# A change to a kernel

A Trainium2 kernel in Tile. Each change is traced through the code before it is run; then its result is given, and at the end why.

## The inputs

From the reference program:

~~~python
D_MODEL = 2048
BATCH = 1
SEQ = 256
DEPTH = 1
DEC_BATCH = 8
DEC_SEQ = 4
PAST_LEN = 2048
PAGE_SIZE = 128
D_RNN = D_MODEL // 2
RNN_BLOCKS = 16
RNN_BW = D_RNN // RNN_BLOCKS
CONV_W = 4
LRU_C = 8.0
D_GMLP = D_MODEL // 2
CHUNK = 128
GMLP_GROUPS = 8
GMLP_GW = D_GMLP // GMLP_GROUPS
D_FF = 5632
ALPHA = (2.0 * DEPTH) ** 0.25
BETA = (8.0 * DEPTH) ** -0.25
LN_EPS = 1e-5
N_MOD = 9
IN_COLS = 2 * D_RNN + 2 * D_GMLP + 2 * D_MODEL
kernel_name = "hybrid_rglru_chunkgmlp_macaron_decode_step"
_drawn_inputs = setup_inputs
def setup_inputs(seed: int = 0) -> dict:
    key = jax.random.key(seed)
    ks = jax.random.split(key, 32)
    f32 = jnp.float32
    L = DEPTH
    def nrm(k, shape, scale):
        return jax.random.normal(k, shape, f32) * scale
    a8 = jax.random.uniform(ks[20], (L, D_RNN), f32, 0.9, 0.999)
    a = a8 ** (1.0 / LRU_C)
    lam = jnp.log(a) - jnp.log1p(-a)
    return {
        'x_prompt': nrm(ks[0], (BATCH, SEQ, D_MODEL), 1.0),
        'x_sample': nrm(ks[1], (DEC_BATCH, DEC_SEQ, D_MODEL), 1.0),
        'state_conv': nrm(ks[2], (L, DEC_BATCH, CONV_W - 1, D_RNN), 1.0),
        'state_h': nrm(ks[3], (L, DEC_BATCH, D_RNN), 0.5),
        'c_prompt': nrm(ks[4], (BATCH, D_MODEL), 1.0),
        'c_sample': nrm(ks[5], (DEC_BATCH, D_MODEL), 1.0),
        'w_ada': nrm(ks[6], (L, D_MODEL, N_MOD * D_MODEL), 0.5 * D_MODEL ** -0.5),
        'b_ada': nrm(ks[7], (L, N_MOD * D_MODEL), 0.02),
        'ffn1_w_gu': nrm(ks[8], (L, D_MODEL, 2 * D_FF), D_MODEL ** -0.5),
        'ffn1_w_down': nrm(ks[9], (L, D_FF, D_MODEL), BETA * D_FF ** -0.5),
        'ffn2_w_gu': nrm(ks[10], (L, D_MODEL, 2 * D_FF), D_MODEL ** -0.5),
        'ffn2_w_down': nrm(ks[11], (L, D_FF, D_MODEL), BETA * D_FF ** -0.5),
        'w_in': nrm(ks[12], (L, D_MODEL, IN_COLS), D_MODEL ** -0.5),
        'conv_w': nrm(ks[13], (L, CONV_W, D_RNN), CONV_W ** -0.5),
        'conv_b': nrm(ks[14], (L, D_RNN), 0.02),
        'lru_wa': nrm(ks[15], (L, RNN_BLOCKS, RNN_BW, RNN_BW), RNN_BW ** -0.5),
        'lru_ba': nrm(ks[16], (L, D_RNN), 0.02),
        'lru_wx': nrm(ks[17], (L, RNN_BLOCKS, RNN_BW, RNN_BW), RNN_BW ** -0.5),
        'lru_bx': nrm(ks[18], (L, D_RNN), 0.02),
        'lru_lambda': lam,
        'gmlp_ln_g': 1.0 + nrm(ks[21], (L, D_GMLP), 0.02),
        'gmlp_ln_b': nrm(ks[22], (L, D_GMLP), 0.02),
        'gmlp_ws': nrm(ks[23], (L, GMLP_GROUPS, CHUNK, CHUNK), CHUNK ** -0.5),
        'gmlp_bs': 1.0 + nrm(ks[24], (L, GMLP_GROUPS, CHUNK), 0.1),
        'w_pa': nrm(ks[25], (L, D_RNN, D_MODEL), D_RNN ** -0.5),
        'w_pb': nrm(ks[26], (L, D_GMLP, D_MODEL), D_GMLP ** -0.5),
        'w_out': nrm(ks[27], (L, D_MODEL, D_MODEL), BETA * D_MODEL ** -0.5),
        'ln_g': 1.0 + nrm(ks[28], (L, 3, D_MODEL), 0.02),
        'ln_b': nrm(ks[29], (L, 3, D_MODEL), 0.02),
    }
def setup_inputs(seed=0):
    import zlib
    import numpy as np
    out = dict(_drawn_inputs(seed))
    spreads = {}
    factors = {'lru_ba': 8.0, 'lru_bx': 7.461, 'gmlp_ln_g': 2.747, 'gmlp_ln_b': 2.827, 'gmlp_bs': 6.547}
    for name, (base, spread) in spreads.items():
        noise = np.random.default_rng([zlib.crc32(name.encode()), seed]).standard_normal(out[name].shape)
        drawn = base * np.exp(spread * noise) if base else spread * noise
        out[name] = __import__('jax').numpy.asarray(drawn.astype(out[name].dtype))
    for name, factor in factors.items():
        out[name] = (out[name] * factor).astype(out[name].dtype)
    return out
~~~

## The kernel

This version passes the check below.

~~~python
from contextlib import ExitStack
import numpy as np
import concourse.bass as bass
import concourse.tile as tile
from concourse import mybir
from concourse._compat import with_exitstack
from concourse.masks import make_identity
F32 = mybir.dt.float32
F32R = mybir.dt.float32r
AF = mybir.ActivationFunctionType
ALU = mybir.AluOpType
P = 128
D = 2048
KD = D // P
SEQ = 256
DB, DS = 8, 4
NS = DB * DS
T = SEQ + NS
DR = 1024
KR = DR // P
DFF = 5632
JF = DFF // P
JH = JF // 2
CW = 4
G = 8
CH = 128
NC = 1 + DB
NM = 9
CB = 8
ALPHA = 2.0 ** 0.25
EPS = 1e-5
LRU_C = 8.0
XP = SEQ + CW - 1
NXP = XP + DB * (DS + CW - 1)
TTS = ((0, 0, P, 0), (P, P, P, 0), (T - P, SEQ, NS, P - NS))
KFIRST = 3
def gu_order(first):
    order = []
    if first:
        for f, n in Ada.FIRST:
            order += [(k, a) for j in range(JH) for a in (j, JF + j) for k in range(f, f + n)]
    for half in range(1 if first else 0, 2):
        js = list(range(half * JH, (half + 1) * JH))
        groups = [js[:KFIRST]] + [[j] for j in js[KFIRST:]] if half == 0 else [[j] for j in js]
        for g in groups:
            accs = [a for j in g for a in (j, JF + j)]
            if len(g) > 1:
                order += [(k, a) for k in range(KD) for a in accs]
            else:
                order += [(k, a) for a in accs for k in range(KD)]
    return order
def down_order():
    return [(k, o) for half in range(2) for o in range(KD) for k in range(half * JH, (half + 1) * JH)]
XR, GR, GU, GV, GA, GB = 0, KR, 2 * KR, 3 * KR, 4 * KR, 4 * KR + KD
def in_order():
    order = [(k, XR + i) for k in range(KD) for i in range(2 * KFIRST)]
    rest = [XR + i for i in range(2 * KFIRST, KR)] + [GV + i for i in range(KR)] + [GR + i for i in range(KR)]
    rest += [GU + i for i in range(KR)]
    for m in range(KD):
        rest += [GA + m, GB + m]
    return order + [(k, o) for o in rest for k in range(KD)]
def ab_order():
    return [(k, o) for m in range(KD) for o in (m, KD + m) for k in range(KR)]
def out_order():
    return [(k, o) for half in range(2) for o in range(KD) for k in range(half * KR, (half + 1) * KR)]
def relay(w, order):
    k, n = w.shape
    v = w.reshape(k // P, P, n // P, P)
    idx = np.array(order)
    b = v[idx[:, 0], :, idx[:, 1], :]
    return np.ascontiguousarray(b.reshape(-1, CB, P, P).transpose(0, 2, 1, 3).reshape(-1, P, CB * P))
def cols(v):
    v = np.asarray(v)
    return np.ascontiguousarray(v.reshape(v.shape[:-1] + (-1, P)).transpose((v.ndim,) + tuple(range(v.ndim - 1)) + (v.ndim - 1,)))
class Ada:
    FIRST = ((0, 1), (1, 2), (3, 3), (6, 4), (10, 6))
    VECTORS = (2, 3, 4, 5, 6, 7, 8)
    def __init__(self, k):
        self.k = k
        self.pieces, self.vectors = 0, -1
        self.steps = self.run()
    @classmethod
    def groups(cls):
        out = []
        for f, n in cls.FIRST:
            if n < 3:
                out.append([[(0, f, n), (1, f, n)]])
            else:
                w = n if n < 5 else n // 2
                out.append([[(v, f + i, w)] for v in range(2) for i in range(0, n, w)])
        return out + [[[(v, 4 * j, 4)] for j in range(4)] for v in cls.VECTORS]
    @classmethod
    def units(cls, groups):
        ks = 4 // len(groups)
        return [[(i * ks + q, g) for g in range(len(groups)) for q in range(ks)] for i in range(KD // ks)]
    @classmethod
    def layout(cls, w):
        w = w.reshape(KD, P, NM * KD, P)
        out = {}
        for n, groups in enumerate(cls.groups()):
            cut = [np.concatenate([w[:, :, v * KD + t:v * KD + t + m] for v, t, m in g], axis=2) for g in groups]
            units = [np.stack([cut[g][k].reshape(P, -1) for k, g in u], axis=1) for u in cls.units(groups)]
            per = 512 // units[0].shape[2]
            out[f"w_ada{n}"] = np.stack([np.concatenate(units[i:i + per], axis=1) for i in range(0, len(units), per)])
        return out
    def product(self, n, groups):
        k, nc = self.k, self.k.nc
        dram = k.I[f"w_ada{n}"]
        units = self.units(groups)
        width = dram.shape[3]
        per = 512 // width
        ps = k.aux.tile([P, 512], F32, tag="aux", name=f"ada{n}")
        for i, u in enumerate(units):
            if i % per == 0:
                raw = k.wp.tile([P, 4 * per, width], F32, tag="ada", name=f"wa{n}_{i}", bufs=2)
                nc.sync.dma_start(raw, dram[i // per])
            for j, (kk, _) in enumerate(u):
                nc.tensor.matmul(ps[32 * j:32 * j + 32, :width], k.cT[:, kk, :], raw[:, 4 * (i % per) + j, :],
                                 start=(i == 0), stop=(i == len(units) - 1))
            if i < len(units) - 1:
                yield
        sb = k.tmp.tile([P, 512], F32, tag="adas", name=f"adas{n}", bufs=1)
        nc.scalar.copy(sb[:, :width], ps[:, :width])
        tp = k.aux.tile([P, 4, 4, 32], F32, tag="aux", name=f"adat{n}")
        for c in range(width // P):
            nc.tensor.transpose(tp[:, c, :, :].rearrange("p j n -> p (j n)"), sb[:, c * P:(c + 1) * P], k.ident)
        ks = 4 // len(groups)
        for g, parts in enumerate(groups):
            c = 0
            for v, t, m in parts:
                mod = k.mods[v][:, t:t + m, :]
                for q in range(ks):
                    other = mod if q else k.b_ada[:, v, t:t + m].unsqueeze(2).to_broadcast([P, m, NC])
                    nc.vector.tensor_tensor(mod, tp[:, c:c + m, g * ks + q, :NC], other, ALU.add)
                if v in (1, 4, 7):
                    nc.vector.tensor_scalar(mod, mod, 1.0, None, ALU.add)
                if v in (2, 8):
                    nc.vector.tensor_scalar(mod, mod, 0.5, None, ALU.mult)
                c += m
    def run(self):
        for n, groups in enumerate(self.groups()):
            yield from self.product(n, groups)
            if n < len(self.FIRST):
                self.pieces += 1
            else:
                self.vectors = self.VECTORS[n - len(self.FIRST)]
            yield
    def step(self):
        next(self.steps, None)
    def until_piece(self, n):
        while self.pieces < n:
            next(self.steps)
    def until(self, v):
        while self.vectors < v:
            next(self.steps)
class Stream:
    def __init__(self, k, name, dram):
        self.k, self.name, self.dram, self.i = k, name, dram, 0
    def next(self):
        k, nc = self.k, self.k.nc
        c, b = divmod(self.i, CB)
        if b == 0:
            k.tick()
            n = f"{self.name}{c}"
            first = k.tc.high_priority(offset=k.ahead)
            first.__enter__()
            raw = k.wp.tile([P, CB * P], F32, tag="raw", name=f"r_{n}", bufs=4)
            nc.sync.dma_start(raw, self.dram[c])
            self.wh = k.wp.tile([P, CB * P], F32R, tag="wh", name=f"h_{n}", bufs=3)
            self.wl = k.wp.tile([P, CB * P], F32R, tag="wl", name=f"l_{n}", bufs=3)
            i = nc.scalar.copy(self.wh, raw)
            if k.ahead < 30:
                k.tc.keep_in_program_order(i)
            nc.vector.tensor_tensor(self.wl, raw, self.wh.bitcast(F32), ALU.subtract)
            first.__exit__(None, None, None)
        self.i += 1
        s = slice(b * P, (b + 1) * P)
        return self.wh[:, s], self.wl[:, s]
class Kernel:
    def __init__(self, ctx, tc, I, O):
        self.tc, self.nc = tc, tc.nc
        self.I, self.O = I, O
        pool = lambda **kw: ctx.enter_context(tc.tile_pool(**kw))
        self.const = pool(name="const", bufs=1)
        self.wp = pool(name="wp", bufs=2)
        self.act = pool(name="act", bufs=1)
        self.tmp = pool(name="tmp", bufs=2)
        self.mm = pool(name="mm", bufs=6, space=bass.MemoryType.PSUM)
        self.aux = pool(name="aux", bufs=2, space=bass.MemoryType.PSUM)
        self.n = 0
        self.debt, self.rate = 0.0, 0.0
        self.ada = None
        self.ahead = 0
    def tick(self):
        self.debt += self.rate
        while self.debt >= 1.0:
            self.debt -= 1.0
            self.ada.step()
    def uid(self):
        self.n += 1
        return self.n
    def acc(self):
        return self.mm.tile([P, 512], F32, tag="mm", name=f"mm{self.uid()}")[:, :T]
    def tt(self, dtype=F32):
        return self.act.tile([P, T], dtype, tag="t", name=f"t{self.uid()}", bufs=48)
    def block(self, ps, st, x, first, last):
        nc = self.nc
        wh, wl = st.next()
        nc.tensor.matmul(ps, wh, x[0], start=first, stop=False)
        nc.tensor.matmul(ps, wh, x[1], start=False, stop=False)
        nc.tensor.matmul(ps, wl, x[0], start=False, stop=last)
    def gemm(self, ps, st, xs):
        for k, x in enumerate(xs):
            self.block(ps, st, x, k == 0, k == len(xs) - 1)
    def gemm_k_outer(self, accs, st, xs):
        for k, x in enumerate(xs):
            for ps in accs:
                self.block(ps, st, x, k == 0, k == len(xs) - 1)
    def split(self, x, new):
        nc = self.nc
        hi = new(F32R)
        lo = new(F32R)
        nc.scalar.copy(hi, x)
        nc.vector.tensor_tensor(lo, x, hi.bitcast(F32), ALU.subtract)
        return hi, lo
    @staticmethod
    def smp(ap):
        return ap.rearrange("p (b t) -> p b t", t=DS)
    @staticmethod
    def per(ap, n=DS):
        return ap.unsqueeze(2).to_broadcast([P, DB, n])
    def modulate(self, z, k, scale, shift):
        nc = self.nc
        u = self.tmp.tile([P, T], F32, tag="w", name=f"u32_{self.uid()}", bufs=4)
        us = self.smp(u[:, SEQ:])
        nc.gpsimd.tensor_tensor(us, self.smp(z[:, SEQ:]), self.per(scale[:, k, 1:]), ALU.mult)
        nc.gpsimd.tensor_tensor(us, us, self.per(shift[:, k, 1:]), ALU.add)
        nc.vector.tensor_scalar(u[:, :SEQ], z[:, :SEQ], scale[:, k, 0:1], shift[:, k, 0:1], ALU.mult, ALU.add)
        return self.split(u, lambda d: self.act.tile([P, T], d, tag="u", name=f"u{self.uid()}", bufs=2 * KD))
    def residual(self, o, ps, gate):
        nc = self.nc
        y = self.y
        t = self.tmp.tile([P, NS], F32, tag="rs", name=f"rs{self.uid()}", bufs=2)
        nc.vector.tensor_tensor(self.smp(t), self.smp(ps[:, SEQ:]), self.per(gate[:, o, 1:]), ALU.mult)
        nc.vector.scalar_tensor_tensor(y[:, o, :SEQ], ps[:, :SEQ], gate[:, o, 0:1], y[:, o, :SEQ], ALU.mult, ALU.add)
        nc.vector.tensor_tensor(y[:, o, SEQ:], y[:, o, SEQ:], t, ALU.add)
    def ln_begin(self):
        self.sum, self.sq, self.shift = self.tt(), self.tt(), None
    def ln_stats(self, o):
        nc, y = self.nc, self.y
        add = lambda out, a, b: nc.vector.tensor_tensor(out, a, b, ALU.add)
        if o < 3:
            if o:
                add(self.sum, y[:, 0, :] if o == 1 else self.sum, y[:, o, :])
            return
        if o == 3:
            add(self.sum, self.sum, y[:, o, :])
            ps = self.acc()
            nc.tensor.matmul(ps, self.ones, self.sum, start=True, stop=True)
            self.shift = self.tt()
            nc.scalar.mul(self.shift, ps, 4.0)
        for t in (range(4) if o == 3 else (o,)):
            d = y[:, t, :]
            nc.vector.tensor_tensor(d, d, self.shift, ALU.subtract)
            if t == 0:
                nc.scalar.activation(self.sq, d, AF.Square)
                continue
            q = self.tmp.tile([P, T], F32, tag="w", name=f"q{self.uid()}", bufs=4)
            nc.scalar.activation(q, d, AF.Square)
            add(self.sum, y[:, 0, :] if t == 1 else self.sum, d)
            add(self.sq, self.sq, q)
    def ln_end(self):
        nc = self.nc
        ps = self.acc()
        for c, x in enumerate((self.sum, self.sq)):
            for i, (s, _, _, _) in enumerate(TTS):
                nc.tensor.matmul(ps[:, 3 * c + i:3 * c + i + 1], x[:, s:s + P], self.ones[:, 0:1], start=True, stop=True)
        st = self.tmp.tile([P, 2, 3], F32, tag="mv", name=f"mv{self.uid()}", bufs=2)
        sq = self.tmp.tile([P, 3], F32, tag="msq", name=f"msq{self.uid()}", bufs=2)
        nc.vector.tensor_copy(st, ps[:, :6].rearrange("p (c i) -> p c i", c=2))
        nc.vector.tensor_tensor(sq, st[:, 0, :], st[:, 0, :], ALU.mult)
        nc.vector.tensor_tensor(sq, st[:, 1, :], sq, ALU.subtract)
        nc.vector.tensor_scalar(sq, sq, 0.0, EPS, ALU.max, ALU.add)
        nc.gpsimd.tensor_tensor(st[:, 1, :], sq, self.mhalf[:, :3], ALU.pow)
        out = []
        for c in range(2):
            ps = self.acc()
            for i, (_, d, n, s) in enumerate(TTS):
                nc.tensor.matmul(ps[:, d:d + n], st[:, c, i:i + 1].to_broadcast([P, P]), self.ident[:, s:s + n],
                                 start=True, stop=True)
            sb = self.tmp.tile([P, T], F32, tag="w", name=f"ln{self.uid()}", bufs=4)
            nc.scalar.copy(sb, ps)
            out.append((ps, sb))
        return out
    def inv_std(self, mv):
        nc = self.nc
        nc.vector.tensor_scalar(mv[:, :, 1], mv[:, :, 1], EPS, None, ALU.add)
        nc.gpsimd.tensor_tensor(mv[:, :, 1], mv[:, :, 1], self.mhalf[:, :mv.shape[1]], ALU.pow)
    def ln_apply(self, o, mean, rstd):
        nc = self.nc
        z = self.y[:, o, :]
        nc.vector.tensor_tensor(z, z, mean[o > 0], ALU.subtract)
        nc.vector.tensor_tensor(z, z, rstd[o > 0], ALU.mult)
        return z
    def ln_mod(self, which, sh, sc):
        nc = self.nc
        scale = self.tmp.tile([P, KD, NC], F32, tag="lsc", name=f"lsc{which}", bufs=1)
        shift = self.tmp.tile([P, KD, NC], F32, tag="lsh", name=f"lsh{which}", bufs=1)
        wide = lambda a: a.unsqueeze(2).to_broadcast([P, KD, NC])
        nc.vector.tensor_tensor(scale, self.mods[sc], wide(self.ln_g[:, which, :]), ALU.mult)
        nc.vector.tensor_tensor(shift, self.mods[sc], wide(self.ln_b[:, which, :]), ALU.mult)
        nc.vector.tensor_tensor(shift, shift, self.mods[sh], ALU.add)
        return scale, shift
    def ln_residual(self, o, which):
        self.nc.scalar.activation(self.y[:, o, :], self.y[:, o, :], AF.Identity,
                                  bias=self.ln_ab[:, which, o:o + 1], scale=self.ln_ag[:, which, o:o + 1])
    def ffn(self, name, us, gate):
        nc = self.nc
        gu = Stream(self, f"{name}g", self.I[f"{name}_gu"])
        dn = Stream(self, f"{name}d", self.I[f"{name}_down"])
        def glu(g, v):
            s = self.tmp.tile([P, T], F32, tag="w", name=f"silu{self.uid()}", bufs=4)
            nc.scalar.activation(s, g, AF.Silu)
            nc.vector.tensor_tensor(s, s, v, ALU.mult)
            return self.split(s, self.tt)
        for half in range(2):
            hs = []
            n = JH
            if half == 0 and us is None:
                hs = self.first_half(gu, glu)
                us = self.us
                n = 0
            elif half == 0:
                accs = [self.acc() for _ in range(2 * KFIRST)]
                self.gemm_k_outer(accs, gu, us)
                for j in range(KFIRST):
                    hs.append(glu(accs[2 * j], accs[2 * j + 1]))
                n -= KFIRST
            for _ in range(n):
                g = self.acc()
                self.gemm(g, gu, us)
                v = self.acc()
                self.gemm(v, gu, us)
                hs.append(glu(g, v))
            if half == 1:
                self.ln_begin()
            else:
                self.ada.until(8 if name == "f2" else 2)
            for o in range(KD):
                ps = self.acc()
                self.gemm(ps, dn, hs)
                self.residual(o, ps, gate)
                if half == 1:
                    self.ln_stats(o)
    def first_half(self, gu, glu):
        nc = self.nc
        self.us, hs = [], []
        part = {}
        pieces = Ada.FIRST
        for c, (f, n) in enumerate(pieces):
            self.ada.until_piece(c + 1)
            (nc.sync if c else nc.scalar).dma_start(self.y[:, f:f + n, :], self.I["x"][:, f:f + n, :])
            for k in range(f, f + n):
                self.us.append(self.modulate(self.y[:, k, :], k, self.mods[1], self.mods[0]))
            if c + 1 < len(pieces):
                steps = len(Ada.units(Ada.groups()[c + 1]))
                self.rate = steps / (0.8 * JH * 2 * n / CB)
            else:
                self.rate = 0.24
            for j in range(JH):
                done = []
                for q in range(2):
                    ps = self.acc()
                    self.gemm(ps, gu, self.us[f:f + n])
                    if c == 0:
                        part[j, q] = self.tt()
                        if q == 0:
                            nc.scalar.copy(part[j, q], ps)
                        else:
                            nc.vector.tensor_copy(part[j, q], ps)
                    else:
                        nc.vector.tensor_tensor(part[j, q], part[j, q], ps, ALU.add)
                self.ahead = min(400, self.ahead + 5)
                if c + 1 == len(pieces):
                    hs.append(glu(part[j, 0], part[j, 1]))
        for k in range(KD):
            nc.scalar.mul(self.y[:, k, :], self.y[:, k, :], ALPHA)
        self.load_params()
        return hs
    def load_consts(self):
        nc, c, I = self.nc, self.const, self.I
        self.ident = c.tile([P, P], F32, name="ident")
        make_identity(nc, self.ident)
        self.ones = c.tile([P, P], F32, name="ones")
        nc.gpsimd.memset(self.ones, 1.0 / D)
        self.mhalf = c.tile([P, 4], F32, name="mhalf")
        nc.gpsimd.memset(self.mhalf, -0.5)
        self.cT = c.tile([P, KD, 32], F32, name="cT")
        nc.scalar.dma_start(self.cT, I["c"])
        nc.scalar.activation(self.cT, self.cT, AF.Silu)
        self.b_ada = c.tile([P, NM, KD], F32, name="b_ada")
        nc.scalar.dma_start(self.b_ada, I["b_ada"])
        self.y = self.act.tile([P, KD, T], F32, name="y")
        self.mods = [c.tile([P, KD, NC], F32, name=f"mod{v}") for v in range(NM)]
    def load_params(self):
        nc, c, I = self.nc, self.const, self.I
        self.ln_g = c.tile([P, 3, KD], F32, name="ln_g")
        nc.gpsimd.dma_start(self.ln_g, I["ln_g"])
        self.ln_b = c.tile([P, 3, KD], F32, name="ln_b")
        nc.gpsimd.dma_start(self.ln_b, I["ln_b"])
        self.ln_ag = c.tile([P, 2, KD], F32, name="ln_ag")
        self.ln_ab = c.tile([P, 2, KD], F32, name="ln_ab")
        nc.vector.tensor_scalar(self.ln_ag, self.ln_g[:, :2, :], ALPHA, None, ALU.mult)
        nc.vector.tensor_scalar(self.ln_ab, self.ln_b[:, :2, :], ALPHA, None, ALU.mult)
        self.rp = c.tile([P, 8, KR], F32, name="rp")
        nc.gpsimd.dma_start(self.rp, I["rp"])
        self.stc = c.tile([P, KR, DB, CW - 1], F32, name="stc")
        nc.gpsimd.dma_start(self.stc, I["state_conv"])
        self.sth = c.tile([P, KR, DB], F32, name="sth")
        nc.gpsimd.dma_start(self.sth, I["state_h"])
        self.ncv = c.tile([P, KR, NC, CW - 1], F32, name="ncv")
        self.nh = c.tile([P, KR, NC], F32, name="nh")
    def decay(self):
        nc, c = self.nc, self.const
        lam = self.rp[:, 7, :]
        t = [c.tile([P, KR], F32, name=f"sp{i}") for i in range(4)]
        neg, ab, s, p = t
        self.tc.keep_in_program_order(nc.vector.tensor_scalar(neg, lam, -1.0, None, ALU.mult))
        nc.vector.tensor_tensor(ab, lam, neg, ALU.max)
        nc.scalar.activation(s, ab, AF.Exp, scale=-1.0)
        nc.vector.tensor_scalar(p, s, 2.0, None, ALU.add)
        nc.vector.reciprocal(p, p)
        nc.vector.tensor_tensor(s, s, p, ALU.mult)
        nc.vector.tensor_tensor(ab, s, s, ALU.mult)
        nc.vector.memset(p, 1.0 / 17)
        for n in (15, 13, 11, 9, 7, 5, 3, 1):
            nc.vector.tensor_tensor(p, p, ab, ALU.mult)
            nc.vector.tensor_scalar(p, p, 1.0 / n, None, ALU.add)
        nc.vector.tensor_tensor(p, p, s, ALU.mult)
        nc.vector.tensor_scalar(neg, neg, 0.0, None, ALU.max)
        nc.vector.scalar_tensor_tensor(p, p, 2.0, neg, ALU.mult, ALU.add)
        self.ls = c.tile([P, KR], F32, name="ls")
        nc.vector.tensor_scalar(self.ls, p, -LRU_C, None, ALU.mult)
    def conv(self, i, ps):
        nc = self.nc
        xp = self.tmp.tile([P, NXP], F32, tag="xp", name=f"xp{i}", bufs=2)
        xs = xp[:, XP:].rearrange("p (b t) -> p b t", b=DB)
        nc.gpsimd.memset(xp[:, :CW - 1], 0.0)
        nc.gpsimd.tensor_copy(xs[:, :, :CW - 1], self.stc[:, i])
        nc.scalar.copy(xp[:, CW - 1:XP], ps[:, :SEQ])
        nc.scalar.copy(xs[:, :, CW - 1:], self.smp(ps[:, SEQ:]))
        nc.gpsimd.tensor_copy(self.ncv[:, i, 0, :], xp[:, SEQ:XP])
        nc.gpsimd.tensor_copy(self.ncv[:, i, 1:, :], xs[:, :, DS:])
        xc = self.tt()
        for dst, src in ((xc[:, :SEQ], lambda k: xp[:, k:k + SEQ]), (self.smp(xc[:, SEQ:]), lambda k: xs[:, :, k:k + DS])):
            w = lambda k: self.rp[:, k, i:i + 1]
            nc.vector.tensor_scalar(dst, src(0), w(0), self.rp[:, 4, i:i + 1], ALU.mult, ALU.add)
            for k in range(1, CW):
                nc.vector.scalar_tensor_tensor(dst, src(k), w(k), dst, ALU.mult, ALU.add)
        return xc
    def gates(self, i, xc):
        nc = self.nc
        out = []
        for w, b in ((self.wa, 5), (self.wx, 6)):
            ps = self.aux.tile([P, 512], F32, tag="aux", name=f"gate{self.uid()}")[:, :T]
            nc.tensor.matmul(ps, w[:, i * P:(i + 1) * P], xc, start=True, stop=True)
            s = self.tt()
            nc.scalar.activation(s, ps, AF.Sigmoid, bias=self.rp[:, b, i:i + 1])
            out.append(s)
        return out
    def lru(self, xcs, rs, igs):
        nc = self.nc
        ths = []
        for i in range(KR):
            r = rs[i]
            nc.vector.tensor_scalar(r, r, self.ls[:, i:i + 1], None, ALU.mult)
        for i in range(KR):
            th = self.tt()
            nc.scalar.activation(th, rs[i], AF.Tanh, scale=-1.0)
            nc.scalar.activation(rs[i], rs[i], AF.Exp)
            ths.append(th)
        for i in range(KR):
            sq = self.tmp.tile([P, T], F32, tag="w", name=f"sq{i}", bufs=4)
            nc.vector.tensor_tensor(sq, rs[i], rs[i], ALU.mult)
            nc.vector.scalar_tensor_tensor(ths[i], sq, 1.0, ths[i], ALU.add, ALU.mult)
        for i in range(KR):
            nc.scalar.activation(ths[i], ths[i], AF.Sqrt)
        for i in range(KR):
            a, b, m = rs[i], igs[i], ths[i]
            nc.vector.memset(m[:, 0:1], 1.0)
            nc.vector.tensor_tensor(b, b, m, ALU.mult)
            nc.vector.tensor_tensor(b, b, xcs[i], ALU.mult)
            a0 = self.smp(a[:, SEQ:])[:, :, 0]
            b0 = self.smp(b[:, SEQ:])[:, :, 0]
            t = self.tmp.tile([P, DB], F32, tag="h0", name=f"h0_{i}", bufs=2)
            nc.vector.tensor_tensor(t, a0, self.sth[:, i], ALU.mult)
            nc.vector.tensor_tensor(b0, b0, t, ALU.add)
            nc.vector.memset(a0, 0.0)
            nc.vector.tensor_tensor_scan(m, a, b, 0.0, ALU.mult, ALU.add)
            nc.vector.tensor_copy(self.nh[:, i, 0:1], m[:, SEQ - 1:SEQ])
            nc.vector.tensor_copy(self.nh[:, i, 1:], self.smp(m[:, SEQ:])[:, :, DS - 1])
        return ths
    def big(self, name):
        return self.act.tile([P, 1024], F32, tag="big", name=name, bufs=4)
    def gmlp(self, gvs):
        nc, I = self.nc, self.I
        gam, bet = self.big("gam"), self.big("bet")
        nc.sync.dma_start(gam, I["gmlp_g"].partition_broadcast(P))
        nc.sync.dma_start(bet, I["gmlp_b"].partition_broadcast(P))
        wst = self.big("wst")
        nc.sync.dma_start(wst, I["ws"])
        w3 = wst.rearrange("p (g t) -> p g t", g=G)
        nc.gpsimd.affine_select(w3, w3, [[0, G], [1, CH]], ALU.is_ge, 0.0, base=0, channel_multiplier=-1)
        bst = self.big("bst")
        nc.sync.dma_start(bst, I["bs"].partition_broadcast(P))
        b3 = bst.rearrange("p (g t) -> p g t", g=G)
        wss = self.const.tile([P, G, NS], F32, name="wss")
        nc.scalar.dma_start(wss, I["ws_s"])
        nc.gpsimd.affine_select(wss, wss, [[0, G], [1, NS]], ALU.is_ge, 0.0, base=P - NS, channel_multiplier=-1)
        out = [self.tt() for _ in range(G)]
        for i, (src, dst, n, first) in enumerate(TTS):
            v = self.act.tile([P, DR], F32, tag="vtok", name=f"vtok{i}", bufs=1)
            st = self.tmp.tile([P, 1, 2, 6], F32, tag="gst", name=f"gst{i}", bufs=2)
            for h in range(2):
                tp = self.aux.tile([P, 4, P], F32, tag="aux", name=f"gvt{i}_{h}")
                for q in range(4):
                    nc.tensor.transpose(tp[:, q, :], gvs[4 * h + q][:, src:src + P], self.ident)
                nc.scalar.copy(v[:, 512 * h:512 * h + 512], tp.rearrange("p a b -> p (a b)"))
                nc.vector.bn_stats(st[:, 0, h, :], v[:, 512 * h:512 * h + 512])
            mv = self.tmp.tile([P, 1, 2], F32, tag="gmv", name=f"gmv{i}", bufs=2)
            nc.vector.bn_aggr(mv[:, 0, :], st[:, 0, :, :])
            self.inv_std(mv)
            nc.vector.tensor_scalar(v, v, mv[:, 0, 0:1], mv[:, 0, 1:2], ALU.subtract, ALU.mult)
            nc.vector.tensor_tensor(v, v, gam, ALU.mult)
            nc.vector.tensor_tensor(v, v, bet, ALU.add)
            if i == 2:
                nc.sync.dma_start(self.O["new_v"], v[first:first + n, :])
            for h in range(2):
                ps = self.aux.tile([P, 4, P], F32, tag="aux", name=f"gsp{i}_{h}")
                for q in range(4):
                    g = 4 * h + q
                    w = w3[:, g, :] if i < 2 else wss[:, g, :]
                    nc.tensor.matmul(ps[:, q, :n], v[:, g * P:(g + 1) * P], w, start=True, stop=True)
                for q in range(4):
                    g = 4 * h + q
                    if i < 2:
                        nc.vector.tensor_tensor(out[g][:, dst:dst + n], ps[:, q, :], b3[:, g, :], ALU.add)
                    else:
                        nc.vector.tensor_tensor(self.smp(out[g][:, dst:dst + n]), self.smp(ps[:, q, :n]),
                                                b3[:, g, :DS].unsqueeze(1).to_broadcast([P, DB, DS]), ALU.add)
        return out
    def mixing(self, us, gate):
        nc, I = self.nc, self.I
        win = Stream(self, "in", I["w_in"])
        wab = Stream(self, "ab", I["w_ab"])
        wo = Stream(self, "wo", I["w_out"])
        self.decay()
        self.wa, self.wx = self.big("wa"), self.big("wx")
        nc.sync.dma_start(self.wa, I["lru_wa"])
        nc.sync.dma_start(self.wx, I["lru_wx"])
        xcs, rs, igs = [], [], []
        def rnn(i, ps):
            xc = self.conv(i, ps)
            r, g = self.gates(i, xc)
            xcs.append(xc), rs.append(r), igs.append(g)
        accs = [self.acc() for _ in range(2 * KFIRST)]
        self.gemm_k_outer(accs, win, us)
        for i, ps in enumerate(accs):
            rnn(i, ps)
        for i in range(2 * KFIRST, KR):
            ps = self.acc()
            self.gemm(ps, win, us)
            rnn(i, ps)
        gvs = []
        for i in range(KR):
            ps = self.acc()
            self.gemm(ps, win, us)
            gv = self.tt()
            nc.scalar.copy(gv, ps)
            gvs.append(gv)
        hs = self.lru(xcs, rs, igs)
        nc.sync.dma_start(self.O["new_conv"], self.ncv)
        nc.sync.dma_start(self.O["new_h"], self.nh)
        sm = self.gmlp(gvs)
        As, Bs = [], []
        for i in range(KR):
            ps = self.acc()
            self.gemm(ps, win, us)
            s = self.tmp.tile([P, T], F32, tag="w", name=f"gelu{i}", bufs=4)
            nc.scalar.activation(s, ps, AF.Gelu_apprx_tanh)
            nc.vector.tensor_tensor(s, s, hs[i], ALU.mult)
            As.append(self.split(s, self.tt))
        for i in range(KR):
            ps = self.acc()
            self.gemm(ps, win, us)
            nc.vector.tensor_tensor(sm[i], sm[i], ps, ALU.mult)
            Bs.append(self.split(sm[i], self.tt))
        for half in range(2):
            ms = []
            for _ in range(KR):
                sg = []
                for q in range(2):
                    ps = self.acc()
                    self.gemm(ps, win, us)
                    s = self.tmp.tile([P, T], F32, tag="w", name=f"sg{self.uid()}", bufs=4)
                    nc.scalar.activation(s, ps, AF.Sigmoid)
                    sg.append(s)
                for q, xs in enumerate((As, Bs)):
                    ps = self.acc()
                    self.gemm(ps, wab, xs)
                    nc.vector.tensor_tensor(sg[q], sg[q], ps, ALU.mult)
                nc.vector.tensor_tensor(sg[0], sg[0], sg[1], ALU.add)
                ms.append(self.split(sg[0], self.tt))
            if half == 1:
                self.ln_begin()
            for o in range(KD):
                ps = self.acc()
                self.gemm(ps, wo, ms)
                self.residual(o, ps, gate)
                if half == 1:
                    self.ln_stats(o)
    def run(self):
        nc = self.nc
        self.load_consts()
        self.ada = Ada(self)
        m = self.mods
        self.ffn("f1", None, m[2])
        self.ada.until(4)
        for which in range(2):
            scale, shift = self.ln_mod(which, *((3, 4), (6, 7))[which])
            mean, rstd = self.ln_end()
            us = []
            for k in range(KD):
                z = self.ln_apply(k, mean, rstd)
                us.append(self.modulate(z, k, scale, shift))
                self.ln_residual(k, which)
            if which == 0:
                self.mixing(us, m[5])
                self.ada.until(7)
            else:
                self.ffn("f2", us, m[8])
        mean, rstd = self.ln_end()
        for k in range(KD):
            z = self.ln_apply(k, mean, rstd)
            nc.scalar.activation(z, z, AF.Identity, bias=self.ln_b[:, 2, k:k + 1], scale=self.ln_g[:, 2, k:k + 1])
            nc.sync.dma_start(self.O["y"][:, k, :], z)
@with_exitstack
def trunk_kernel(ctx: ExitStack, tc: tile.TileContext, I, O):
    Kernel(ctx, tc, I, O).run()
OUTS = {
    "y": (P, KD, T),
    "new_conv": (P, KR, NC, CW - 1),
    "new_h": (P, KR, NC),
    "new_v": (NS, DR),
}
def layout(x):
    x = {k: np.asarray(v) for k, v in x.items()}
    f = np.float32
    A = {}
    xt = np.concatenate([x["x_prompt"][0], x["x_sample"].reshape(NS, D)], axis=0)
    A["x"] = xt.T.reshape(KD, P, T).transpose(1, 0, 2)
    c = np.zeros((P, KD, 32), f)
    c[:, :, :NC] = np.concatenate([x["c_prompt"], x["c_sample"]], axis=0).T.reshape(KD, P, NC).transpose(1, 0, 2)
    A["c"] = c
    A.update(Ada.layout(x["w_ada"][0]))
    A["b_ada"] = x["b_ada"][0].reshape(NM, KD, P).transpose(2, 0, 1)
    A["ln_g"] = cols(x["ln_g"][0])
    A["ln_b"] = cols(x["ln_b"][0])
    A["rp"] = cols(np.concatenate([x["conv_w"][0], x["conv_b"], x["lru_ba"], x["lru_bx"], x["lru_lambda"]], axis=0))
    A["state_conv"] = x["state_conv"][0].reshape(DB, CW - 1, KR, P).transpose(3, 2, 0, 1)
    A["state_h"] = x["state_h"][0].reshape(DB, KR, P).transpose(2, 1, 0)
    for n in ("lru_wa", "lru_wx"):
        w = np.zeros((P, KR, P), f)
        for i in range(KR):
            for h in range(2):
                s = slice(64 * h, 64 * h + 64)
                w[s, i, s] = x[n][0, 2 * i + h]
        A[n] = w.reshape(P, KR * P)
    A["gmlp_g"] = x["gmlp_ln_g"][0]
    A["gmlp_b"] = x["gmlp_ln_b"][0]
    A["ws"] = x["gmlp_ws"][0].transpose(2, 0, 1).reshape(CH, G * CH)
    ws = np.zeros((P, G, NS), f)
    for b in range(DB):
        ws[P - NS + DS * b:P - NS + DS * (b + 1), :, DS * b:DS * (b + 1)] = x["gmlp_ws"][0, :, :DS, :DS].transpose(2, 0, 1)
    A["ws_s"] = ws
    A["bs"] = x["gmlp_bs"][0].reshape(-1)
    A["f1_gu"] = relay(x["ffn1_w_gu"][0], gu_order(True))
    A["f1_down"] = relay(x["ffn1_w_down"][0], down_order())
    A["f2_gu"] = relay(x["ffn2_w_gu"][0], gu_order(False))
    A["f2_down"] = relay(x["ffn2_w_down"][0], down_order())
    A["w_in"] = relay(x["w_in"][0], in_order())
    A["w_ab"] = relay(np.concatenate([x["w_pa"][0], x["w_pb"][0]], axis=1), ab_order())
    A["w_out"] = relay(x["w_out"][0], out_order())
    return {k: np.ascontiguousarray(v) for k, v in A.items()}
def unlay(r):
    y = r["y"].transpose(2, 1, 0).reshape(T, D)
    conv = r["new_conv"].transpose(2, 3, 1, 0).reshape(NC, CW - 1, DR)
    h = r["new_h"].transpose(2, 1, 0).reshape(NC, DR)
    c = np.ascontiguousarray
    return (
        c(y[:SEQ][None]),
        c(y[SEQ:].reshape(DB, DS, D)),
        c(conv[:1][None]),
        c(h[:1][None]),
        c(conv[1:][None]),
        c(h[1:][None]),
        c(r["new_v"].reshape(1, DB, DS, DR)),
    )
def kernel(**inputs):
    import concourse.bacc as bacc
    from concourse.bass_utils import run_bass_kernel_spmd
    arrays = layout(inputs)
    nc = bacc.Bacc("TRN2", target_bir_lowering=False, num_devices=1)
    I = {n: nc.dram_tensor(f"in_{n}_dram", a.shape, F32, kind="ExternalInput").ap() for n, a in arrays.items()}
    O = {n: nc.dram_tensor(f"out_{n}_dram", s, F32, kind="ExternalOutput").ap() for n, s in OUTS.items()}
    with tile.TileContext(nc) as tc:
        trunk_kernel(tc, I, O)
    r = run_bass_kernel_spmd(nc, [{f"in_{n}_dram": a for n, a in arrays.items()}], core_ids=[0])
    return unlay({n: r.results[0][f"out_{n}_dram"] for n in OUTS})
~~~

## The check

Each version is built for the chip and then run in the instruction-level simulator with its race detector on. The run must end, and the outputs must be finite and agree with the reference within bounds. A version can fail by a data race, a semaphore race, a deadlock, NaN or inf, wrong values, a read of memory that it has not written, or a refusal by the build. The simulator fills memory that was never written with NaN and refuses most reads of bytes that still belong to an earlier tile. Tile gives a tile its slot at its first write; tiles of one tag take their slots in the order in which the code first writes them, while other ready work may be reordered; a deadlock over slots is found when the kernel is built.

## Change 1, to the kernel above

~~~diff
--- before.py
+++ after.py
@@ -52,13 +52,13 @@
 def down_order():
     return [(k, o) for half in range(2) for o in range(KD) for k in range(half * JH, (half + 1) * JH)]
 XR, GR, GU, GV, GA, GB = 0, KR, 2 * KR, 3 * KR, 4 * KR, 4 * KR + KD
+IN_FIRST = [XR, XR + 1, GV, GV + 1, GV + 2, GV + 3]
 def in_order():
-    order = [(k, XR + i) for k in range(KD) for i in range(2 * KFIRST)]
-    rest = [XR + i for i in range(2 * KFIRST, KR)] + [GV + i for i in range(KR)] + [GR + i for i in range(KR)]
+    rest = [XR + i for i in range(2, KR)] + [GV + i for i in range(4, KR)] + [GR + i for i in range(KR)]
     rest += [GU + i for i in range(KR)]
     for m in range(KD):
         rest += [GA + m, GB + m]
-    return order + [(k, o) for o in rest for k in range(KD)]
+    return [(k, o) for k in range(KD) for o in IN_FIRST] + [(k, o) for o in rest for k in range(KD)]
 def ab_order():
     return [(k, o) for m in range(KD) for o in (m, KD + m) for k in range(KR)]
 def out_order():
@@ -326,6 +326,8 @@
         for half in range(2):
             hs = []
             n = JH
+            if half == 1 and name == "f1":
+                self.decay()
             if half == 0 and us is None:
                 hs = self.first_half(gu, glu)
                 us = self.us
@@ -440,7 +442,9 @@
         nc.vector.tensor_scalar(neg, neg, 0.0, None, ALU.max)
         nc.vector.scalar_tensor_tensor(p, p, 2.0, neg, ALU.mult, ALU.add)
         self.ls = c.tile([P, KR], F32, name="ls")
+        self.nls = c.tile([P, KR], F32, name="nls")
         nc.vector.tensor_scalar(self.ls, p, -LRU_C, None, ALU.mult)
+        nc.vector.tensor_scalar(self.nls, p, LRU_C, None, ALU.mult)
     def conv(self, i, ps):
         nc = self.nc
         xp = self.tmp.tile([P, NXP], F32, tag="xp", name=f"xp{i}", bufs=2)
@@ -463,46 +467,42 @@
         out = []
         for w, b in ((self.wa, 5), (self.wx, 6)):
             ps = self.aux.tile([P, 512], F32, tag="aux", name=f"gate{self.uid()}")[:, :T]
-            nc.tensor.matmul(ps, w[:, i * P:(i + 1) * P], xc, start=True, stop=True)
+            mm = nc.tensor.matmul(ps, w[:, i * P:(i + 1) * P], xc, start=True, stop=True)
+            self.tc.keep_in_program_order(mm)
             s = self.tt()
             nc.scalar.activation(s, ps, AF.Sigmoid, bias=self.rp[:, b, i:i + 1])
             out.append(s)
         return out
     def lru(self, xcs, rs, igs):
         nc = self.nc
-        ths = []
+        ths, sqs = [], []
         for i in range(KR):
-            r = rs[i]
-            nc.vector.tensor_scalar(r, r, self.ls[:, i:i + 1], None, ALU.mult)
-        for i in range(KR):
-            th = self.tt()
-            nc.scalar.activation(th, rs[i], AF.Tanh, scale=-1.0)
-            nc.scalar.activation(rs[i], rs[i], AF.Exp)
+            th, sq = self.tt(), self.tmp.tile([P, T], F32, tag="w", name=f"sq{i}", bufs=4)
+            nc.scalar.activation(th, rs[i], AF.Tanh, scale=self.nls[:, i:i + 1])
+            nc.scalar.activation(rs[i], rs[i], AF.Exp, scale=self.ls[:, i:i + 1])
+            nc.scalar.activation(sq, rs[i], AF.Square)
+            nc.vector.scalar_tensor_tensor(th, sq, 1.0, th, ALU.add, ALU.mult)
             ths.append(th)
         for i in range(KR):
-            sq = self.tmp.tile([P, T], F32, tag="w", name=f"sq{i}", bufs=4)
-            nc.vector.tensor_tensor(sq, rs[i], rs[i], ALU.mult)
-            nc.vector.scalar_tensor_tensor(ths[i], sq, 1.0, ths[i], ALU.add, ALU.mult)
-        for i in range(KR):
             nc.scalar.activation(ths[i], ths[i], AF.Sqrt)
+            nc.gpsimd.memset(ths[i][:, 0:1], 1.0)
         for i in range(KR):
             a, b, m = rs[i], igs[i], ths[i]
-            nc.vector.memset(m[:, 0:1], 1.0)
+            nc.gpsimd.tensor_tensor(b, b, xcs[i], ALU.mult)
             nc.vector.tensor_tensor(b, b, m, ALU.mult)
-            nc.vector.tensor_tensor(b, b, xcs[i], ALU.mult)
             a0 = self.smp(a[:, SEQ:])[:, :, 0]
             b0 = self.smp(b[:, SEQ:])[:, :, 0]
             t = self.tmp.tile([P, DB], F32, tag="h0", name=f"h0_{i}", bufs=2)
-            nc.vector.tensor_tensor(t, a0, self.sth[:, i], ALU.mult)
+            nc.gpsimd.tensor_tensor(t, a0, self.sth[:, i], ALU.mult)
+            nc.gpsimd.memset(a0, 0.0)
             nc.vector.tensor_tensor(b0, b0, t, ALU.add)
-            nc.vector.memset(a0, 0.0)
             nc.vector.tensor_tensor_scan(m, a, b, 0.0, ALU.mult, ALU.add)
-            nc.vector.tensor_copy(self.nh[:, i, 0:1], m[:, SEQ - 1:SEQ])
-            nc.vector.tensor_copy(self.nh[:, i, 1:], self.smp(m[:, SEQ:])[:, :, DS - 1])
+            nc.gpsimd.tensor_copy(self.nh[:, i, 0:1], m[:, SEQ - 1:SEQ])
+            nc.gpsimd.tensor_copy(self.nh[:, i, 1:], self.smp(m[:, SEQ:])[:, :, DS - 1])
         return ths
     def big(self, name):
         return self.act.tile([P, 1024], F32, tag="big", name=name, bufs=4)
-    def gmlp(self, gvs):
+    def gmlp(self, gvs, out):
         nc, I = self.nc, self.I
         gam, bet = self.big("gam"), self.big("bet")
         nc.sync.dma_start(gam, I["gmlp_g"].partition_broadcast(P))
@@ -517,7 +517,6 @@
         wss = self.const.tile([P, G, NS], F32, name="wss")
         nc.scalar.dma_start(wss, I["ws_s"])
         nc.gpsimd.affine_select(wss, wss, [[0, G], [1, NS]], ALU.is_ge, 0.0, base=P - NS, channel_multiplier=-1)
-        out = [self.tt() for _ in range(G)]
         for i, (src, dst, n, first) in enumerate(TTS):
             v = self.act.tile([P, DR], F32, tag="vtok", name=f"vtok{i}", bufs=1)
             st = self.tmp.tile([P, 1, 2, 6], F32, tag="gst", name=f"gst{i}", bufs=2)
@@ -535,12 +534,15 @@
             nc.vector.tensor_tensor(v, v, bet, ALU.add)
             if i == 2:
                 nc.sync.dma_start(self.O["new_v"], v[first:first + n, :])
+            yield
             for h in range(2):
                 ps = self.aux.tile([P, 4, P], F32, tag="aux", name=f"gsp{i}_{h}")
                 for q in range(4):
                     g = 4 * h + q
                     w = w3[:, g, :] if i < 2 else wss[:, g, :]
-                    nc.tensor.matmul(ps[:, q, :n], v[:, g * P:(g + 1) * P], w, start=True, stop=True)
+                    mm = nc.tensor.matmul(ps[:, q, :n], v[:, g * P:(g + 1) * P], w, start=True, stop=True)
+                    if g == 0:
+                        self.tc.keep_in_program_order(mm)
                 for q in range(4):
                     g = 4 * h + q
                     if i < 2:
@@ -548,53 +550,55 @@
                     else:
                         nc.vector.tensor_tensor(self.smp(out[g][:, dst:dst + n]), self.smp(ps[:, q, :n]),
                                                 b3[:, g, :DS].unsqueeze(1).to_broadcast([P, DB, DS]), ALU.add)
-        return out
     def mixing(self, us, gate):
         nc, I = self.nc, self.I
         win = Stream(self, "in", I["w_in"])
         wab = Stream(self, "ab", I["w_ab"])
         wo = Stream(self, "wo", I["w_out"])
-        self.decay()
         self.wa, self.wx = self.big("wa"), self.big("wx")
         nc.sync.dma_start(self.wa, I["lru_wa"])
         nc.sync.dma_start(self.wx, I["lru_wx"])
         xcs, rs, igs = [], [], []
-        def rnn(i, ps):
-            xc = self.conv(i, ps)
-            r, g = self.gates(i, xc)
-            xcs.append(xc), rs.append(r), igs.append(g)
-        accs = [self.acc() for _ in range(2 * KFIRST)]
-        self.gemm_k_outer(accs, win, us)
-        for i, ps in enumerate(accs):
-            rnn(i, ps)
-        for i in range(2 * KFIRST, KR):
-            ps = self.acc()
-            self.gemm(ps, win, us)
-            rnn(i, ps)
-        gvs = []
-        for i in range(KR):
-            ps = self.acc()
-            self.gemm(ps, win, us)
-            gv = self.tt()
-            nc.scalar.copy(gv, ps)
-            gvs.append(gv)
-        hs = self.lru(xcs, rs, igs)
-        nc.sync.dma_start(self.O["new_conv"], self.ncv)
-        nc.sync.dma_start(self.O["new_h"], self.nh)
-        sm = self.gmlp(gvs)
-        As, Bs = [], []
-        for i in range(KR):
-            ps = self.acc()
-            self.gemm(ps, win, us)
+        gvs, As, Bs = [], [], []
+        hs = sm = steps = None
+        def xr(i, ps):
+            xcs.append(self.conv(i, ps))
+        def rgate(i):
+            r, g = self.gates(i, xcs[i])
+            rs.append(r), igs.append(g)
+        def gv(i, ps):
+            gvs.append(self.tt())
+            nc.scalar.copy(gvs[i], ps)
+        def gr(i, ps):
             s = self.tmp.tile([P, T], F32, tag="w", name=f"gelu{i}", bufs=4)
             nc.scalar.activation(s, ps, AF.Gelu_apprx_tanh)
             nc.vector.tensor_tensor(s, s, hs[i], ALU.mult)
             As.append(self.split(s, self.tt))
-        for i in range(KR):
+        def gu(i, ps):
+            nc.vector.tensor_tensor(sm[i], sm[i], ps, ALU.mult)
+            Bs.append(self.split(sm[i], self.tt))
+        accs = [self.acc() for _ in IN_FIRST]
+        self.gemm_k_outer(accs, win, us)
+        for i in range(4):
+            gv(i, accs[2 + i])
+        for i in range(2):
+            xr(i, accs[i])
+        for n, (f, i) in enumerate([(xr, i) for i in range(2, KR)] + [(gv, i) for i in range(4, KR)]
+                                   + [(f, i) for f in (gr, gu) for i in range(KR)]):
             ps = self.acc()
             self.gemm(ps, win, us)
-            nc.vector.tensor_tensor(sm[i], sm[i], ps, ALU.mult)
-            Bs.append(self.split(sm[i], self.tt))
+            if n == 10:
+                sm = [self.tt() for _ in range(G)]
+                steps = self.gmlp(gvs, sm)
+            if n >= 10 and (n - 10) % 3 == 0:
+                next(steps, None)
+            f(i, ps)
+            if n < KR:
+                rgate(n)
+            if n == KR - 1:
+                hs = self.lru(xcs, rs, igs)
+                nc.sync.dma_start(self.O["new_conv"], self.ncv)
+                nc.sync.dma_start(self.O["new_h"], self.nh)
         for half in range(2):
             ms = []
             for _ in range(KR):
~~~

### Trace

1. The hunks in order:
   - `IN_FIRST` and `in_order` change the block order of `w_in`. The k-outer blocks are XR0, XR1, GV0..GV3, and then come XR2..7, GV4..7, GR, GU and GA/GB.
   - `ffn` calls `self.decay()` at half 1 of f1.
   - `decay` adds const tile `nls`, [P, 8].
   - `gates` pins the matmul's order; it uses tag "aux".
   - `lru` folds `ls`/`nls` into activation scales, computes Square on ScalarE into tag "w", and moves small operations to GpSimd.
   - `gmlp` takes `out`, gains one `yield` per token tile and pins one matmul per bank. It uses tags "big", "vtok" and "aux".
   - `mixing` becomes one loop over 26 output blocks that advances `gmlp` in steps. It uses tags "t", "mm", "w" and "aux".

2. Does the stream order match consumption? `gemm_k_outer(accs, win, us)` takes 6 blocks per k: accs[0..1] are XR0 and XR1, accs[2..5] are GV0..3. The code uses `gv(i, accs[2 + i])` and `xr(i, accs[i])`. That is 16·6 = 96 blocks, exactly 12 chunks of CB = 8. The loop list is xr 2..7, gv 4..7, gr 0..7, gu 0..7, the same sequence as `rest`. The GA/GB part is unchanged. The weights match.

3. Is `decay` early enough for its inputs and late enough for `rp`? For f1, `first_half` runs in half 0 and ends with `self.load_params()`, which creates and loads `rp`. Half 1 then calls `decay()`. f2 does not call it again, because of `name == "f1"`. `ls` and `nls` are both written there, long before `lru`. `nls` adds 32 bytes per partition.

4. Is the arithmetic of `lru` kept? Before, r·ls was stored, then tanh(-(r·ls)) and exp(r·ls) were taken. Now Tanh has scale `nls` = +8p and Exp has scale `ls` = -8p, so the arguments are the same. Tanh reads `rs[i]` before Exp overwrites it. Square of the result gives a², as the removed multiply did. The Trainium skill's ScalarE page allows scale as a [128,1] pointer operand. The memset of column 0 comes after Sqrt and before the product with `m`. On GpSimd, `t` reads `a0` before the memset clears it, and the scan reads `a` afterwards. These orders follow tile dependencies, which are tracked. All operands of the moved operations (`a0`, `b`, `t`, `sth`, `xcs`, `nh`, `m`) are in SBUF, so GpSimd may touch them.

5. Are list indices ready in the loop?
   - First trip, n=0: `xr(2)`, then `rgate(0)`; xcs holds 0..2.
   - n=5: `xr(7)`, then `rgate(5)`.
   - n=6 and 7: `gv(4)`, `gv(5)` with `rgate(6)`, `rgate(7)`; xcs holds all 8.
   - n=7: `lru` sees 8 entries of each list. `ncv` was completed by the conv at n=5, before the `new_conv` DMA is traced. `hs` is set before the first `gr` at n=10.
   - `gvs` is complete after n=9, before `gmlp` reads `gvs[7]`.

6. Can the slots of tag "t" (48) deadlock? xcs, rs, igs, ths and gvs make 40. As[0..2] add 6, giving 46. `sm` is first written in the second gmlp step, at n=13. Beyond 48 the tiles wait for xcs, rs and igs, whose last readers are in `lru`, traced at n=7 and needing none of the new tiles. No cycle appears.

7. Tag "big" has 4 slots: wa, wx, gam, bet, then wst and bst. The last two need the release of wa and wx, whose last readers are the gate matmuls at n=7, before gmlp's start at n=10. "vtok" has one slot: v of tile 1 is first written after the gsp matmuls of tile 0 in the same step. No "aux" tile of gmlp or gates is held over a yield, so only the ada accumulator holds one of the two aux slots for long. This closes.

8. When does each piece of `sm` get written? The generator has three token tiles and one `yield` in the middle of each. Its writes into `out[g]` come after the yield:
   - call 1: loads, tile 0 up to the yield; nothing written to `out`.
   - call 2: tile 0 writes columns 0..127; tile 1 up to the yield.
   - call 3: tile 1 writes columns 128..255; tile 2 up to the yield.
   - call 4: tile 2 writes columns 256..287, then the generator ends.
   
   Four calls are needed for a complete `sm`.

9. At which n do the calls fall? `if n >= 10 and (n - 10) % 3 == 0: next(steps, None)` gives n = 10, 13, 16, 19. The list has 6 xr (n 0..5), 4 gv (n 6..9), 8 gr (n 10..17) and 8 gu (n 18..25). So `gu(0)` runs at n=18, with only calls 1 to 3 made. Call 4 comes at n=19, before `gu(1)`.

10. What does `gu(0)` read? `nc.vector.tensor_tensor(sm[i], sm[i], ps, ALU.mult)` covers all T = 288 columns of `sm[0]`. Columns 256..287 come only from the `else` branch for i = 2, `self.smp(out[g][:, dst:dst + n])` with dst = SEQ = 256 and n = 32. No other line writes them beforehand: `sm = [self.tt() for _ in range(G)]` allocates only. Could the scheduler move the tile 2 write ahead? It is traced after both the read and the in-place write of the same bytes, so the dependencies hold it behind them. The read therefore meets bytes with no write under this tile on every schedule.

11. What lies in those bytes? Tag "t" was cycled heavily in f1 and by `lru`, so the slot of `sm[0]` most likely belonged to an earlier tile; the simulator refuses reading such bytes. If never used, it would hold NaN. Either way the fault is the unwritten read. `gu(1)` to `gu(7)` are sound, as call 4 precedes them. Later, call 4 also overwrites the sample columns of `sm[0]` after its split, too late for `Bs[0]`.

12. Weighing: the order of weights, `lru`, `decay` and the slots all close. The certain fault is one trip of the loop: `gu(0)` at n=18 reads 32 sample columns of `sm[0]` that the generator writes only at n=19. It does not depend on timing and is not a race, since tracked dependencies order the accesses, only in the wrong sequence. The forecast is a refused read of memory that this tile has not written.

Verdict before the run: it reads memory that it has not written, or goes out of bounds (chance of passing: 3 in 100).

### Result

The version read memory that it had not written, or went out of bounds.

~~~text
RuntimeError: Attempt to read data for sbuf tensor t700_11658 (id: 1438) accessed memory that's potentially conflicting with
  - t521_8451 (line 205, id: 1030)
~~~

## Trying a fix

Step 9 already found this fault, and steps 8 and 10 give its bytes. The refused tensor t700_11658 is likely `sm[0]`, and t521_8451 the earlier tile of tag "t" whose bytes remain there. All four generator calls must precede n=18; a spacing of 2 supplies that.

~~~diff
--- before.py
+++ after.py
@@ -591,5 +591,5 @@
                 sm = [self.tt() for _ in range(G)]
                 steps = self.gmlp(gvs, sm)
-            if n >= 10 and (n - 10) % 3 == 0:
+            if n >= 10 and (n - 10) % 2 == 0:
                 next(steps, None)
             f(i, ps)
~~~

The calls now fall at n = 10, 12, 14 and 16, so every column of `sm` is written before `gu(0)` at n=18; later calls find an ended generator and return None. `sm` starts after four As tiles, so 40 + 4 + 8 = 52 tiles exceed 48 slots, but xcs, rs and igs are released by `lru`, which needs none of them. A hidden fault in the reordered `lru` is the main remaining risk. Chance of passing: 88 in 100.

The patched version passed the check.

The run confirms the order of `next` before the first `gu`; the patched version was not run on a chip. The patch cures the fault and gives up one output block between gmlp steps. "must precede n=18" is too strict: `next` stands before `f(i, ps)`, so a call on trip 18 still precedes `gu(0)`. Draining the generator there, with the spacing of 3 kept, is another place to mend.

## Why change 1 failed

The rule comes from the simulator's stated behaviour: most reads of bytes that still belong to an earlier tile are refused, and this one was. Allocating `sm` writes nothing, and tracked dependencies keep the traced order, even where that order is wrong.

Before the change `sm = self.gmlp(gvs)` ran to its return before any GR or GU block, so every column was written first.

A chip would be harmed too (not run): stale sample columns are multiplied into `Bs[0]`, which feeds the sample outputs.

The trace in hindsight. Steps 8 to 10 decided it, and the patched version passed once the calls came earlier.

Step 1 is false where it says `gmlp` "pins one matmul per bank": `if g == 0` pins one matmul per token tile, three in all, while the gsp tiles take two banks per token tile, six in all. Nothing in the forecast rests on it.

The other recounts agree: 96 k-outer blocks in 12 chunks, 26 loop trips, 46 tag "t" tiles after `As[0..2]`. Step 11 left open whether the slot held an earlier tile's data or NaN; the message settles it as earlier data. Counting the `uid()` calls gives `t700` as `sm[0]` and `t521` as the `self.sum` of f1's `ln_begin`. The build reached simulation, so the slot deadlock considered in step 6 did not occur.

To carry over. When a block of code becomes a generator advanced from a loop, count the calls needed to reach each write of a shared tile, and see that the call stands in program order before the first read of the bytes which it writes, within one trip as well.
